# Spreading the small matmuls of the key-norm, triangular-merge and WY steps over the PE column tiles

A Trainium2 kernel in Tile, reviewed for correctness before it was run.

## The reference

~~~python
import jax
import jax.numpy as jnp
from jax import lax
import numpy as np
D_MODEL = 1024
BATCH = 1
SEQ = 512
DEPTH = 1
DEC_BATCH = 8
DEC_SEQ = 8
PAST_LEN = 4096
PAGE_SIZE = 128
N_MEM = 256
CONV_WIDTH = 3
D_CONV = D_MODEL
RWKV_HEAD = 64
RWKV_HEADS = D_MODEL // RWKV_HEAD
D_RWKV = RWKV_HEADS * RWKV_HEAD
DECAY_LORA = 64
ICL_LORA = 64
MEM_HEADS = 4
MEM_HEAD_DIM = D_MODEL // MEM_HEADS
D_MEM = MEM_HEADS * MEM_HEAD_DIM
N_BRANCH = 3
D_SHIFT = 3 * D_RWKV + DECAY_LORA + ICL_LORA
D_IN = 4 * D_CONV + D_SHIFT + D_RWKV + 2 * D_MEM + N_BRANCH * D_MODEL
NORM_EPS = 1e-6
GN_EPS = RWKV_HEAD * 1e-5
kernel_name = 'hybrid_shortconv_rwkv7_memxattn_step'
def _in_split_points():
    sizes = [D_CONV, D_CONV, D_CONV, D_CONV,
             D_SHIFT, D_RWKV,
             D_MEM, D_MEM,
             D_MODEL, D_MODEL, D_MODEL]
    pts = []
    acc = 0
    for s in sizes[:-1]:
        acc += s
        pts.append(acc)
    return pts
def _rmsnorm(x, g):
    xf = x.astype(jnp.float32)
    y = xf * lax.rsqrt(jnp.mean(xf * xf, axis=-1, keepdims=True) + NORM_EPS)
    return (y * g.astype(jnp.float32)).astype(x.dtype)
def _short_conv(u, conv_w, conv_b, conv_state):
    t = u.shape[1]
    ext = jnp.concatenate([conv_state.astype(u.dtype), u], axis=1)
    y = conv_b
    for j in range(CONV_WIDTH):
        y = y + ext[:, j:j + t] * conv_w[j]
    return y, ext[:, t:]
def _wkv_step(S, inp):
    r, w, k, v, kk, a = inp
    sa = jnp.einsum('bhvk,bhk->bhv', S, kk)
    S = (S * w[:, :, None, :] - sa[..., None] * (kk * a)[:, :, None, :]
         + v[..., None] * k[:, :, None, :])
    o = jnp.einsum('bhvk,bhk->bhv', S, r)
    return S, o
def _rwkv7(p, prev_row, wkv_state, mu, w0, w_up, a0, a_up, k_k, k_a, r_k, ln_g, ln_b):
    b, t, _ = p.shape
    pf = p.astype(jnp.float32)
    prev = jnp.concatenate([prev_row[:, None].astype(jnp.float32), pf[:, :-1]], axis=1)
    ps = pf + mu.astype(jnp.float32) * (prev - pf)
    r, k, v, wd, ad = jnp.split(ps, [D_RWKV, 2 * D_RWKV, 3 * D_RWKV, 3 * D_RWKV + DECAY_LORA], axis=-1)
    w_log = -jax.nn.softplus(-(w0 + jnp.tanh(wd) @ w_up)) - 0.5
    decay = jnp.exp(-jnp.exp(w_log))
    a = jax.nn.sigmoid(a0 + ad @ a_up)
    heads = lambda z: z.reshape(b, t, RWKV_HEADS, RWKV_HEAD)
    r, k, v, decay, a = heads(r), heads(k), heads(v), heads(decay), heads(a)
    kk = k * k_k.reshape(RWKV_HEADS, RWKV_HEAD)
    kk = kk * lax.rsqrt(jnp.sum(kk * kk, axis=-1, keepdims=True) + 1e-12)
    k = k * (1.0 + (a - 1.0) * k_a.reshape(RWKV_HEADS, RWKV_HEAD))
    seq = tuple(jnp.moveaxis(z, 1, 0) for z in (r, decay, k, v, kk, a))
    s_final, o = lax.scan(_wkv_step, wkv_state.astype(jnp.float32), seq)
    o = jnp.moveaxis(o, 0, 1)
    mean = jnp.mean(o, axis=-1, keepdims=True)
    var = jnp.mean(jnp.square(o - mean), axis=-1, keepdims=True)
    o = ((o - mean) * lax.rsqrt(var + GN_EPS) * ln_g.reshape(RWKV_HEADS, RWKV_HEAD)
         + ln_b.reshape(RWKV_HEADS, RWKV_HEAD))
    o = o + jnp.sum(r * k * r_k, axis=-1, keepdims=True) * v
    return o.reshape(b, t, D_RWKV), p[:, -1], s_final
def _mem_kv(mem, norm_g, w_kv):
    b, m, _ = mem.shape
    kv = _rmsnorm(mem, norm_g) @ w_kv
    mk, mv = jnp.split(kv, 2, axis=-1)
    return (mk.reshape(b, m, MEM_HEADS, MEM_HEAD_DIM), mv.reshape(b, m, MEM_HEADS, MEM_HEAD_DIM))
def _mem_attention(q, mem_k, mem_v):
    b, t, _ = q.shape
    qh = q.reshape(b, t, MEM_HEADS, MEM_HEAD_DIM).astype(jnp.float32)
    s = jnp.einsum('bthd,bmhd->bhtm', qh, mem_k.astype(jnp.float32)) * (MEM_HEAD_DIM ** -0.5)
    pr = jax.nn.softmax(s, axis=-1)
    o = jnp.einsum('bhtm,bmhd->bthd', pr, mem_v.astype(jnp.float32))
    return o.reshape(b, t, D_MEM)
def _layer(x, conv_state, shift_state, wkv_state, mem_k, mem_v,
           norm_g, w_in, conv_w, conv_b, mu, w0, w_up, a0, a_up, k_k, k_a, r_k,
           ln_g, ln_b, w_branch, w_out):
    xn = _rmsnorm(x, norm_g)
    proj = xn @ w_in
    (h, b_gate, c_gate, g_conv, p_shift, g_rwkv, q_mem, g_mem,
     m_conv, m_rwkv, m_mem) = jnp.split(proj, _in_split_points(), axis=-1)
    y_conv, conv_new = _short_conv(c_gate * h, conv_w, conv_b, conv_state)
    y_conv = b_gate * y_conv * jax.nn.silu(g_conv)
    y_rwkv, shift_new, wkv_new = _rwkv7(p_shift, shift_state, wkv_state, mu, w0, w_up, a0, a_up,
                                        k_k, k_a, r_k, ln_g, ln_b)
    y_rwkv = y_rwkv.astype(x.dtype) * jax.nn.silu(g_rwkv)
    y_mem = _mem_attention(q_mem, mem_k, mem_v).astype(x.dtype) * jax.nn.silu(g_mem)
    merged = (jax.nn.sigmoid(m_conv) * (y_conv @ w_branch[0])
              + jax.nn.sigmoid(m_rwkv) * (y_rwkv @ w_branch[1])
              + jax.nn.sigmoid(m_mem) * (y_mem @ w_branch[2]))
    return x + merged @ w_out, conv_new, shift_new, wkv_new
def setup_inputs(seed: int = 0) -> dict:
    key = jax.random.key(seed)
    ks = jax.random.split(key, 32)
    nrm = lambda k, shape, s: jax.random.normal(k, shape, jnp.float32) * s
    H, N = RWKV_HEADS, RWKV_HEAD
    return {
        'x_prompt': nrm(ks[0], (BATCH, SEQ, D_MODEL), 1.0),
        'x_sample': nrm(ks[1], (DEC_BATCH, DEC_SEQ, D_MODEL), 1.0),
        'mem_prompt': nrm(ks[2], (BATCH, N_MEM, D_MODEL), 1.0),
        'cache_mem_k': nrm(ks[3], (DEPTH, DEC_BATCH, N_MEM, MEM_HEADS, MEM_HEAD_DIM), 1.0),
        'cache_mem_v': nrm(ks[4], (DEPTH, DEC_BATCH, N_MEM, MEM_HEADS, MEM_HEAD_DIM), 1.0),
        'state_conv': nrm(ks[5], (DEPTH, DEC_BATCH, CONV_WIDTH - 1, D_CONV), 1.0),
        'state_shift': nrm(ks[6], (DEPTH, DEC_BATCH, D_SHIFT), 1.0),
        'state_wkv': nrm(ks[7], (DEPTH, DEC_BATCH, H, N, N), 0.3),
        'norm_in': 1.0 + nrm(ks[8], (DEPTH, D_MODEL), 0.02),
        'w_in': nrm(ks[9], (DEPTH, D_MODEL, D_IN), D_MODEL ** -0.5),
        'conv_w': nrm(ks[10], (DEPTH, CONV_WIDTH, D_CONV), CONV_WIDTH ** -0.5),
        'conv_b': nrm(ks[11], (DEPTH, D_CONV), 0.02),
        'shift_mu': jax.random.uniform(ks[12], (DEPTH, D_SHIFT), jnp.float32),
        'decay_w0': jax.random.uniform(ks[13], (DEPTH, D_RWKV), jnp.float32, -4.0, 1.0),
        'decay_up': nrm(ks[14], (DEPTH, DECAY_LORA, D_RWKV), 0.1),
        'icl_a0': nrm(ks[15], (DEPTH, D_RWKV), 0.1),
        'icl_up': nrm(ks[16], (DEPTH, ICL_LORA, D_RWKV), 0.5 * ICL_LORA ** -0.5),
        'k_k': 0.85 + nrm(ks[17], (DEPTH, D_RWKV), 0.05),
        'k_a': 1.0 + nrm(ks[18], (DEPTH, D_RWKV), 0.05),
        'r_k': nrm(ks[19], (DEPTH, H, N), 0.1),
        'ln_x_g': 1.0 + nrm(ks[20], (DEPTH, D_RWKV), 0.02),
        'ln_x_b': nrm(ks[21], (DEPTH, D_RWKV), 0.02),
        'norm_mem': 1.0 + nrm(ks[22], (DEPTH, D_MODEL), 0.02),
        'w_mem_kv': nrm(ks[23], (DEPTH, D_MODEL, 2 * D_MEM), D_MODEL ** -0.5),
        'w_branch': nrm(ks[24], (DEPTH, N_BRANCH, D_CONV, D_MODEL), D_CONV ** -0.5),
        'w_out': nrm(ks[25], (DEPTH, D_MODEL, D_MODEL), D_MODEL ** -0.5),
        'norm_final': 1.0 + nrm(ks[26], (D_MODEL,), 0.02),
    }
def reference(x_prompt, x_sample, mem_prompt, cache_mem_k, cache_mem_v, state_conv, state_shift,
              state_wkv, norm_in, w_in, conv_w, conv_b, shift_mu, decay_w0, decay_up, icl_a0,
              icl_up, k_k, k_a, r_k, ln_x_g, ln_x_b, norm_mem, w_mem_kv, w_branch, w_out,
              norm_final):
    bp = x_prompt.shape[0]
    hp, hs = x_prompt, x_sample
    mk_p, mv_p, conv_p, shift_p, wkv_p = [], [], [], [], []
    conv_s, shift_s, wkv_s = [], [], []
    for l in range(DEPTH):
        lw = (norm_in[l], w_in[l], conv_w[l], conv_b[l], shift_mu[l], decay_w0[l], decay_up[l],
              icl_a0[l], icl_up[l], k_k[l], k_a[l], r_k[l], ln_x_g[l], ln_x_b[l],
              w_branch[l], w_out[l])
        mk, mv = _mem_kv(mem_prompt, norm_mem[l], w_mem_kv[l])
        zc = jnp.zeros((bp, CONV_WIDTH - 1, D_CONV), x_prompt.dtype)
        zs = jnp.zeros((bp, D_SHIFT), x_prompt.dtype)
        zw = jnp.zeros((bp, RWKV_HEADS, RWKV_HEAD, RWKV_HEAD), jnp.float32)
        hp, cp, sp, wp = _layer(hp, zc, zs, zw, mk, mv, *lw)
        hs, cs, ss, ws = _layer(hs, state_conv[l], state_shift[l], state_wkv[l],
                                cache_mem_k[l], cache_mem_v[l], *lw)
        mk_p.append(mk); mv_p.append(mv)
        conv_p.append(cp); shift_p.append(sp); wkv_p.append(wp)
        conv_s.append(cs); shift_s.append(ss); wkv_s.append(ws)
    y_prompt = _rmsnorm(hp, norm_final)
    y_sample = _rmsnorm(hs, norm_final)
    return (y_prompt, y_sample, jnp.stack(mk_p), jnp.stack(mv_p), jnp.stack(conv_p),
            jnp.stack(shift_p), jnp.stack(wkv_p), jnp.stack(conv_s), jnp.stack(shift_s),
            jnp.stack(wkv_s))
_first_inputs = setup_inputs
def setup_inputs(seed=0):
    import zlib
    import numpy as np
    out = dict(_first_inputs(seed))
    spreads = {}
    factors = {}
    for name, (base, spread) in spreads.items():
        noise = np.random.default_rng([zlib.crc32(name.encode()), seed]).standard_normal(out[name].shape)
        drawn = base * np.exp(spread * noise) if base else spread * noise
        out[name] = jnp.asarray(drawn.astype(out[name].dtype))
    for name, factor in factors.items():
        out[name] = (out[name] * factor).astype(out[name].dtype)
    return out
_narrow_inputs = setup_inputs
def setup_inputs(seed=0):
    out = dict(_narrow_inputs(seed))
    wider = {'conv_b': 10.84, 'ln_x_g': 11.19, 'ln_x_b': 10.37, 'norm_mem': 3.17, 'norm_final': 3.14}
    for name, times in wider.items():
        mean = out[name].mean()
        out[name] = (mean + times * (out[name] - mean)).astype(out[name].dtype)
    return out
_drawn_inputs = setup_inputs
def setup_inputs(seed=0):
    import zlib
    import numpy as np
    out = dict(_drawn_inputs(seed))
    spreads = {}
    factors = {}
    for name, (base, spread) in spreads.items():
        noise = np.random.default_rng([zlib.crc32(name.encode()), seed]).standard_normal(out[name].shape)
        drawn = base * np.exp(spread * noise) if base else spread * noise
        out[name] = jnp.asarray(drawn.astype(out[name].dtype))
    for name, factor in factors.items():
        out[name] = (out[name] * factor).astype(out[name].dtype)
    return out
~~~

## The kernel before

This version passed the check below.

Parts that the change does not touch are left out, as marked.

~~~python
from contextlib import ExitStack
import numpy as np
import concourse.bass as bass
import concourse.tile as tile
from concourse import mybir
from concourse._compat import with_exitstack
F32 = mybir.dt.float32
F32R = mybir.dt.float32r
AF = mybir.ActivationFunctionType
ALU = mybir.AluOpType
AX = mybir.AxisListType
PSUM = bass.MemoryType.PSUM
DRAM = bass.MemoryType.DRAM
TICK = [0]
KBUF = (7, 9)
KB = 2
WARM = 12
XS = (2, 3, 5, 6)
AH = 3
LK = 1
XL2 = 4
MLAG = 51
XLAG = 19
CB = 2
MANUAL = {mybir.EngineType.PE}
T = 576
HT = 288
CD = float(np.exp(-0.5))
PCOL = {}
# ... lines 30 to 35 left out
NPAR = _n
CCOL = {}
# ... lines 38 to 41 left out
NCONST = _n
WH, WB, WC, WG, WP, WGR, WQ, WGM, WM = 0, 8, 16, 24, 32, 57, 65, 73, (81, 89, 97)
# ... lines 44 to 47 left out
def sm(t):
    return v3(t)[:, :, 256:288]
def cs(c):
    return slice(c * 64, c * 64 + 64)
def c9(t):
# ... lines 53 to 55 left out
PARTS = ((slice(0, 256), 256), (slice(256, 576), 320))
@with_exitstack
def hybrid_step(ctx, tc, x_nat, x_t, mem_t, w_in, w_br, w_mk, w_mv, w_o, kc, vc, swkv,
# ... lines 59 to 61 left out
    V, S, G, TE, DMA = (nc.vector, nc.scalar, nc.gpsimd, nc.tensor, nc.sync)
# ... lines 63 to 69 left out
    cst = ctx.enter_context(tc.tile_pool(name="cst", bufs=1))
    wp = ctx.enter_context(tc.tile_pool(name="wp", bufs=2))
    keep = ctx.enter_context(tc.tile_pool(name="keep", bufs=1))
    drp = ctx.enter_context(tc.tile_pool(name="drp", bufs=2, space=DRAM))
    pm = ctx.enter_context(tc.tile_pool(name="pm", bufs=2, space=PSUM))
    psd = ctx.enter_context(tc.tile_pool(name="psd", bufs=2, space=PSUM))
    pch = ctx.enter_context(tc.tile_pool(name="pch", bufs=1, space=PSUM))
    NC1 = CCOL["init"][0]
    idt = cst.tile([128, 128], F32, name="idt")
    NX = NC1 - 128
    con = cst.tile([128, NX + 200 + 128 + T // 2], F32, name="con", tag="cx")
    par = cst.tile([128, NPAR], F32, name="par")
    DMA.dma_start(out=par, in_=par_d)
    def cc(n):
        a, b = CCOL[n]
        return con[:, a - 128:b - 128]
# ... lines 86 to 94 left out
    nhalf = cst.tile([128, 16], F32, name="nhalf")
# ... lines 96 to 100 left out
    omm = cst.tile([128, 25], F32, name="omm")
    V.tensor_scalar(omm, pcs("mu"), -1.0, 1.0, op0=ALU.mult, op1=ALU.add)
    w0h = cst.tile([128, 16], F32, name="w0h")
    a, b = PCOL["w0"][0], PCOL["a0"][1]
    V.tensor_scalar(w0h, par[:, a:b], 0.5, None, op0=ALU.mult)
    kah = cst.tile([128, 16], F32, name="kah")
    V.tensor_scalar(kah[:, 0:8], pcs("k_a"), 0.5, None, op0=ALU.mult)
    V.tensor_scalar(kah[:, 8:16], pcs("k_a"), -0.5, 1.0, op0=ALU.mult, op1=ALU.add)
    cvo = cst.tile([128, 8, 18], F32, name="cvo")
    sho = cst.tile([128, 25, 9], F32, name="sho")
    xh = keep.tile([128, 8, T], F32R, name="xh", tag="s1")
    xl = keep.tile([128, 8, T], F32R, name="xl", tag="s2")
    def inv_rms(tr, ntok, half, pool, ones, lags, out):
        nt = (ntok + 127) // 128
        sq = pool.tile([128, ntok], F32, name="sq")
        for k in range(8):
            t = pool.tile([128, ntok], F32, name="xn", bufs=2)
            act(sq if k == 0 else t, tr[k], AF.Square)
            if k:
                tt(V, sq, sq, t, ALU.add)
        yield lags[0]
        z = psd.tile([128, 512], F32, name="s")
        ss = pool.tile([128, nt], F32, name="ss")
        rs = pool.tile([128, nt], F32, name="rs%d" % nt)
        for i in range(nt):
            n = min(128, ntok - i * 128)
            TE.matmul(z[0:n, i:i + 1], sq[:, i * 128:i * 128 + n], ones[:, 0:1], start=True, stop=True)
        nf = ntok // 128
        for q in (slice(0, nf), slice(nf, nt))[:1 + (nt > nf)]:
            n = 128 if q.start == 0 else ntok - nf * 128
            V.tensor_scalar(ss[0:n, q], z[0:n, q], 1.0 / 1024, 1e-6, op0=ALU.mult, op1=ALU.add)
            tt(G, rs[0:n, q], ss[0:n, q], nhalf[0:n, q], ALU.pow)
        dgs = []
        for i in range(nt):
            n = min(128, ntok - i * 128)
            dg = pool.tile([128, 128], F32, name="dg%d" % i)
# ... lines 137 to 139 left out
        bc = [pch.tile([128, 512], F32, name=n) for n in "co"[:ntok // half]]
        for i in range(nt):
            n = min(128, ntok - i * 128)
            t0 = i * 128
            while t0 < i * 128 + n:
                h = t0 // half
                t1 = min(i * 128 + n, (h + 1) * half)
                TE.matmul(bc[h][:, t0 - h * half:t1 - h * half], ones[0:n],
                          dgs[i][0:n, t0 - i * 128:t1 - i * 128], start=True, stop=True)
                t0 = t1
        out += [rs, bc]
    lw = [cst.tile([128, 1024], F32R, name="lw%d" % i) for i in range(2)]
    up, dn = slice(0, 64), slice(64, 128)
    def stacks(out, a, b):
        act(out[0][up], a[up])
# ... lines 155 to 157 left out
    def lora_weights(pool):
        for i in range(2):
            cols = slice(512 * i, 512 * i + 512)
            a, b = (pool.tile([128, 512], F32, name="lt", bufs=4) for _ in range(2))
            DMA.dma_start(out=a, in_=lora_d[:, cols])
# ... lines 163 to 169 left out
    def wload(src, pool=wp, bufs=(3, 3)):
        out = []
        for i in range(2):
            w = pool.tile([128, 512], F32, name="w", bufs=bufs[0])
            DMA.dma_start(out=w, in_=src[:, i * 512:i * 512 + 512])
            h = pool.tile([128, 512], F32R, name="wh", bufs=bufs[1])
            l = pool.tile([128, 512], F32R, name="wl", bufs=bufs[1])
# ... lines 177 to 181 left out
    def mm(src, rh=None, rl=None, n=HT, ps=None, parts=None):
# ... lines 183 to 186 left out
        if ps is None:
            ps = pm.tile([128, 2, 512], F32, name="m")
        for k in range(8):
            h, l = parts[k // 4]
            f = slice(k % 4 * 128, k % 4 * 128 + 128)
            for i, (a, b) in enumerate(((h, rh), (h, rl), (l, rh))):
                for hf in range(nh):
# ... lines 194 to 224 left out
    SLOTS = ("s3", "s3c", "s3d", "s3b")
    with tc.tile_pool(name="xi", bufs=1) as xi:
        mtr = xi.tile([128, 8, 256], F32, name="mtr")
        trs = [keep.tile([128, 2, T], F32, name="tr", tag=t) for t in SLOTS]
        tr = [trs[k // 2][:, k % 2, :] for k in range(8)]
        ones = xi.tile([128, 128], F32, name="ones")
        V.memset(ones, 1.0)
        mh = xi.tile([128, 8, 256], F32R, name="mh")
        ml = xi.tile([128, 8, 256], F32R, name="ml")
# ... lines 234 to 239 left out
        kst = keep.tile([128, 8, 256], F32, name="kst", tag="s4")
        bcs = xi.tile([128, 256], F32, name="bcs")
# ... lines 242 to 244 left out
        def norm_x():
            yield from inv_rms(tr, T, HT, xi, ones, (XLAG, XL2), xrs)
            for k in range(8):
                xn = xi.tile([128, T], F32, name="xn", bufs=2)
# ... lines 249 to 270 left out
        def kv():
            z = psd.tile([128, 512], F32, name="s")
            for _ in range(WARM):
                TE.matmul(z[:, 0:128], ones, ones, start=True, stop=True)
            DMA.dma_start(out=mtr[:, 0], in_=mem_t[:, 0])
            ahead(0)
# ... lines 277 to 283 left out
            for j in range(8):
                if j % 2 == 0:
                    ps = pm.tile([128, 2, 512], F32, name="m")
# ... lines 287 to 290 left out
            pv = [pm.tile([128, 2, 512], F32, name="m") for _ in range(2)]
            for k in range(8):
# ... lines 293 to 300 left out
                for q in range(4):
                    t, n = (q // 2, q % 2) if k == 7 else (q % 2, q // 2)
                    h, l = parts[n]
                    ts = slice(t * 128, t * 128 + 128)
                    for i, (a, b) in enumerate(((mh, h), (mh, l), (ml, h))):
                        TE.matmul(pv[t][:, n, :], a[:, k, ts], b,
                                  start=(k == 0 and i == 0), stop=(k == 7 and i == 2))
                    yield
            for t in range(2):
                st = xi.tile([128, 1024], F32, name="vst")
# ... lines 311 to 317 left out
    def slots(tag, n):
        t = keep.tile([128, n, T], F32, name="t" + tag, tag=tag)
# ... lines 320 to 322 left out
    el = ctx.enter_context(tc.tile_pool(name="el", bufs=1, reuse_waits="tile"))
    def etile(tag, dt=F32, **k):
        return el.tile([128, T], dt, name="e" + tag, tag=tag, **k)
    QT = ("r", "k", "A", "B", "C", "D", "E1", "F")
# ... lines 327 to 334 left out
    with ExitStack() as rctx:
        shf = rctx.enter_context(tc.tile_pool(name="shf", bufs=1, reuse_waits="tile"))
        rw = rctx.enter_context(tc.tile_pool(name="rw", bufs=2, reuse_waits="tile"))
        cvp = rctx.enter_context(tc.tile_pool(name="cvp", bufs=1, reuse_waits="tile"))
        def shift(ps, idx, out, flat=True):
            E = shf.tile([128, 513 + 72], F32, name="E", tag="E")
# ... lines 341 to 352 left out
            if flat:
                out = c9(out)
                stt(out[:, 0:8].rearrange("p (h c) t -> p h (c t)", h=2), ps[:, :, 0:256], om,
                    E[:, 0:512].rearrange("p (h t) -> p h t", h=2), ALU.mult, ALU.add)
            for hf in range(2):
                if not flat:
                    stt(out[:, 4 * hf:4 * hf + 4], c9(ps[:, hf, 0:256]), om,
                        c9(E[:, 256 * hf:256 * hf + 256]), ALU.mult, ALU.add)
                stt(out[:, 8, 32 * hf:32 + 32 * hf].rearrange("p (b t) -> p b t", t=8),
                    ps[:, hf, 256:288].rearrange("p (b t) -> p b t", t=8), om,
                    Es[:, 4 * hf:4 * hf + 4, 0:8], ALU.mult, ALU.add)
        def conv(j):
            U = cvp.tile([128, 514 + 80], F32, name="U")
# ... lines 366 to 369 left out
            c = cvp.tile([128, T], F32, name="c")
# ... lines 371 to 394 left out
            for i in (1, 2):
                stt(pr(y), up(i), w[i], pr(y), ALU.mult, ALU.add)
                for hf in range(2):
                    stt(ys(hf), us(i, hf), w[i], ys(hf), ALU.mult, ALU.add)
            yield "tile"
            ps = yield from mm(w_in[WB + j])
# ... lines 401 to 403 left out
            th = cvp.tile([128, T], F32, name="c")
            act(v3(th), m3(ps), AF.Tanh, scale=0.5)
            stt(v3(th), v3(th), 1.0, m3(ps), ALU.add, ALU.mult)
            tt(G, y, y, th, ALU.mult)
            yield "tile"
        lxt = keep.tile([128, 2, T], F32R, name="lx", tag="s3b")
        lx = [lxt[:, i, :] for i in range(2)]
        xlo = [keep.tile([128, T], F32R, name="xlo", tag="s4b"),
               rw.tile([128, T], F32R, name="xlo1", bufs=1)]
        blkr = rw.tile([128, 128], F32R, name="blkr", bufs=1)
        def lora():
            act(blkr, cc("blk"))
            ps = yield from mm(w_in[WP + 24])
            lor, swp = etile("A"), etile("B")
# ... lines 418 to 425 left out
        sb = rw.tile([128, 2, 128], F32, name="sb", bufs=1)
        G.memset(sb, 0.0)
        zini = rw.tile([108, 352], F32, name="zini", bufs=1)
        S.dma_start(out=zini, in_=const_d[0:108, NC1:NC1 + 352])
        osb = []
        for i in range(2):
            t = rw.tile([128, 5, 2, 64], F32, name="osb%d" % i, bufs=1)
            G.memset(t[64:128, 4], 0.0)
            osb.append(t)
        sel8 = cc("sel").unsqueeze(2).to_broadcast([128, 8, 64])
        def stile():
            return psd.tile([128, 512], F32, name="s")
# ... lines 438 to 442 left out
        HOPU = 6
        HOP = 6
        READY = 56
        INVS = 2
# ... lines 447 to 456 left out
        def prep(p):
            r, k = got[p, 0], got[p, 1]
            fs = slice(p * 128, p * 128 + 128)
            A = etile("A")
            B = etile("B")
            C = etile("C")
            D = etile("D")
            E1 = etile("E1")
            F = etile("F")
            R = etile("R")
            for o, t in ((0, A), (1, B)):
                for hs, n in PARTS:
                    z = stile()
                    TE.matmul(z[:, :n], lw[o][:, fs], lx[o][:, hs], start=True, stop=False)
                    TE.matmul(z[:, :n], lw[o][:, fs], xlo[o][:, hs], start=False, stop=True)
                    act(t[:, hs], z[:, :n], AF.Tanh, scale=0.5, bias=w0h[:, 8 * o + p:8 * o + p + 1])
                yield 5
            act(R, k, AF.Square, scale=pc("k_k", p))
            V.tensor_scalar(A, A, 1.0, None, op0=ALU.add)
            V.tensor_tensor_scan(out=D, data0=rst, data1=A, initial=0.0, op0=ALU.mult, op1=ALU.add)
            yield 5
            tt(V, A, D, A, ALU.subtract)
            act(C, D, AF.Exp, scale=-CD / 2)
            yield 3
            act(D, D, AF.Exp, scale=CD / 2)
            act(F, k, scale=pc("k_k", p))
            act(E1, B, AF.Identity, scale=kah[:, p:p + 1], bias=kah[:, 8 + p:9 + p])
            yield 3
            tt(V, E1, E1, k, ALU.mult)
            act(A, A, AF.Exp, scale=-CD / 2)
            z = stile()
            for c in range(9):
                TE.matmul(z[64:128, 2 * c:2 * c + 2], R[:, cs(c)], cc("blk")[:, 0:128:64], start=True, stop=True)
            rn = rw.tile([128, 9, 2], F32, name="rn", bufs=3)
            rn2 = rn[64:128].rearrange("p c h -> p (c h)")
            V.tensor_scalar(rn2, z[64:128, 0:18], 2.0, 2e-12, op0=ALU.mult, op1=ALU.add)
            V.reciprocal(rn2, rn2)
            yield 5
            while moved[0] < p - 1 or done[0] < p - 1:
                yield 0
            fkb = rw.tile([128, 9, 2, 64], F32, name="fkb", bufs=2)
            fva = fvas[p] = rw.tile([128, 9, 3, 64], F32, name="fva", bufs=2)
            tt(V, fkb[:, :, 0, :], c9(E1), c9(D), ALU.mult)
            tt(G, fva[:, :, 2, :], c9(r), c9(C), ALU.mult)
            tt(V, fva[:, :, 1, :], c9(F), c9(A), ALU.mult)
            tt(V, F, F, D, ALU.mult)
            stt(fkb[:, :, 1, :], c9(B), 1.0, c9(F), ALU.add, ALU.mult)
            pcl = rw.tile([128, 16], F32, name="pcl")
            G.tensor_copy(pcl[:, 0:8], C[:, 0:512].rearrange("p (c t) -> p c t", t=64)[:, :, 63])
            G.tensor_copy(pcl[:, 8:16], C[:, 512:576].rearrange("p (c t) -> p c t", t=8)[:, :, 7])
            yield 8
            def ar(c):
                return fva[:, c, 1:3, :].rearrange("p n t -> p (n t)")
            msk = rw.tile([128, 2, 9, 128], F32, name="msk")
            hr = [slice(64 * h, 64 * h + 64) for h in range(2)]
            for g in range(2):
                zs = [stile(), stile()]
                for i in range(4):
                    c = 4 * g + i
                    for h in range(2):
                        TE.matmul(zs[h][:, i * 128:i * 128 + 128], f2(fkb, c)[hr[h]], ar(c)[hr[h]],
                                  start=True, stop=True)
                for h in range(2):
                    tt(V, msk[:, h, 4 * g:4 * g + 4, :], zs[h].rearrange("p (c t) -> p c t", c=4),
                       cc("mgp").unsqueeze(1).to_broadcast([128, 4, 128]), ALU.mult)
                yield 6
            fks = f2(fkb, 8)
            zs = [stile(), stile()]
            for h in range(2):
                TE.matmul(zs[h][:, 0:128], fks[hr[h]], ar(8)[hr[h]], start=True, stop=True)
            for h in range(2):
                tt(V, msk[:, h, 8, :], zs[h][:, 0:128], cc("mgs"), ALU.mult)
            for h in range(2):
                for e, a in ((V, 0), (G, 64)):
                    mh_ = msk[64:128, h, :, a:a + 64]
                    tt(e, mh_, mh_, rn[64:128, :, h:h + 1].to_broadcast([64, 9, 64]), ALU.mult)
            scr = drp.tile([36, 32, 32], F32, name="scr")
            sco = drp.tile([36, 33, 32], F32, name="sco")
            mu_ = msk.rearrange("p h c t -> p (h c) t")
            for bl in range(2):
                q0 = 64 + 32 * bl
# ... lines 538 to 541 left out
            nin = rw.tile([108, 32, 32], F32, name="nin", bufs=1)
            for q in range(3):
                S.dma_start(out=nin[36 * q:36 * q + 36], in_=scr)
            want[0] = p + 1
            inv_lane.q.append(invert(p, msk, mu_, nin, sco, fkb, fva, pcl, rn))
            while (p, 2) not in got:
                yield 0
# ... lines 549 to 553 left out
            if p == 7:
                orw.extend(slots("s4b", 1))
            for hs, n in PARTS:
                z = stile()
                TE.matmul(z[:, :n], blkr, eh[:, hs], start=True, stop=False)
                TE.matmul(z[:, :n], blkr, el_[:, hs], start=False, stop=True)
                h = int(n > 256)
                tt(V, pr(orw[p])[:, h].rearrange("p (c t) -> p c t", t=64),
# ... lines 562 to 566 left out
        def invert(p, msk, mu_, nin, sco, fkb, fva, pcl, rn):
            yield 28
            zp = pch.tile([128, 512], F32, name="c")
            Z = zp[0:108, 0:352].rearrange("p (m k) -> p m k", k=32)
            tmp = rw.tile([108, 11 * 32], F32, name="tmp", bufs=1)
# ... lines 572 to 585 left out
            for bl in range(2):
                q0 = 64 + 32 * bl
                S.dma_start(out=mu_[q0:q0 + 32, :, 32 * bl:32 * bl + 32],
                              in_=sco[18 * bl:18 * bl + 18, 0:32, :].rearrange("u s t -> s u t"))
            mrg_lane.q.append(merge(p, msk, fkb, fva, pcl, rn, TICK[0] + READY))
        def merge(p, msk, fkb, fva, pcl, rn, ready):
            fks = f2(fkb, 8)
            chk = [None] * 9
            vu = [None] * 9
            def move(g):
                z = stile()
                for i in range(4):
                    TE.transpose(z[:, i * 128:i * 128 + 128], f2(fkb, 4 * g + i), ident)
                t = rw.tile([128, 4, 128], F32, name="chk%d" % g, bufs=1)
                chunk_rows(t, z.rearrange("p (c t) -> p c t", c=4), slice(4 * g, 4 * g + 4))
                chk[4 * g:4 * g + 4] = [t[:, i, :] for i in range(4)]
                yield 5
                z = stile()
                for i in range(4):
                    TE.transpose(z[:, i * 128:i * 128 + 128],
                                 fva[:, 4 * g + i, 0:2, :].rearrange("p n t -> p (n t)"), ident)
                t = rw.tile([128, 4, 128], F32, name="vu%d" % g, bufs=1)
                act(t, z.rearrange("p (c t) -> p c t", c=4))
                vut[g] = t
                vu[4 * g:4 * g + 4] = [t[:, i, :] for i in range(4)]
            def chunk_rows(out, z, cl):
                act(out[0:64], z[0:64])
                n = cl.stop - cl.start
                tt(V, out[64:128].rearrange("p c (h t) -> p c h t", h=2),
                   z[64:128].rearrange("p c (h t) -> p c h t", h=2),
                   rn[64:128, cl, :].unsqueeze(3).to_broadcast([64, n, 2, 64]), ALU.mult)
            def wy(cl):
                n = len(cl)
                za, zw = stile(), stile()
                for i, c in enumerate(cl):
                    for h in range(2):
                        hs = slice(h * 64, h * 64 + 64)
                        TE.matmul(za[64:128, i * 128 + h * 64:i * 128 + h * 64 + 64], msk[0:64, h, c, 0:64],
                                  vu[c][0:64, hs], start=True, stop=True)
                        TE.matmul(zw[64 * h:64 * h + 64, i * 64:i * 64 + 64], vu[c][64:128, hs],
                                  msk[64:128, h, c, 0:64], start=True, stop=True)
                yt = el.tile([128, n, 128], F32, name="yt", tag="v", bufs=2)
                act(yt[64:128], za[64:128, 0:128 * n].rearrange("p (c t) -> p c t", c=n))
                if n == 4:
                    V.tensor_copy(fva[:, cl[0]:cl[0] + 4, 1, :], zw[:, 0:256].rearrange("p (c t) -> p c t", t=64))
                else:
                    V.tensor_copy(rws[:, 0, :], zw[:, 0:64])
                yield 5
                z = stile()
                for i, c in enumerate(cl):
                    for h in range(2):
                        hs = slice(h * 64, h * 64 + 64)
                        TE.matmul(z[64:128, i * 128 + h * 64:i * 128 + h * 64 + 64], msk[64:128, h, c, 0:64],
                                  yt[64:128, i, hs], start=True, stop=True)
                act(vut[cl[0] // 4][64:128], z[64:128, 0:128 * n].rearrange("p (c t) -> p c t", c=n))
                for c in cl:
                    ys[c] = True
            ys = [None] * 9
            vut = [None] * 3
            rws = rw.tile([128, 2, 64], F32, name="rws", bufs=1)
            while prog[0] < 9 * (p - 1) + 4 or (p, 2) not in got:
                yield 0
            yield from move(0)
            while TICK[0] < ready:
                yield 0
            t1 = el.tile([128, 16, 32], F32, name="t1", tag="v", bufs=2)
            for h in range(2):
                V.transpose(t1[64:96, 8 * h:8 * h + 8, :], msk[64:96, h, 0:8, 0:32])
            yield 4
            z = stile()
            for u in range(16):
                h, c = u // 8, u % 8
                TE.matmul(z[96:128, u * 32:u * 32 + 32], msk[64:96, h, c, 32:64], t1[64:96, u, :],
                          start=True, stop=True)
            act(t1[96:128], z[96:128].rearrange("p (u t) -> p u t", u=16))
            yield 5
            z = stile()
            for u in range(16):
                h, c = u // 8, u % 8
                TE.matmul(z[64:96, u * 32:u * 32 + 32], t1[96:128, u, :], msk[96:128, h, c, 32:64],
                          start=True, stop=True)
            for h in range(2):
                V.tensor_copy(msk[64:96, h, 0:8, 32:64],
                              z[64:96, h * 256:h * 256 + 256].rearrange("p (u t) -> p u t", u=8))
            yield 7
            yield from wy([0, 1, 2, 3])
            chain_lane.q.append(chain(p, msk, fva, chk, vu, ys, rws, pcl))
            while prog[0] < 9 * (p - 1) + 8:
                yield 0
            yield from move(1)
            yield 5
            yield from wy([4, 5, 6, 7])
            while snew[0] < p:
                yield 0
            z = stile()
            TE.transpose(z[:, 0:128], fks, ident)
            TE.transpose(z[:, 128:256], fva[:, 8, 0:2, :].rearrange("p n t -> p (n t)"), ident)
            t = rw.tile([128, 2, 128], F32, name="chs", bufs=1)
            z = z[:, 0:256].rearrange("p (c t) -> p c t", c=2)
            chunk_rows(t[:, 0:1], z[:, 0:1], slice(8, 9))
            act(t[:, 1], z[:, 1])
            G.tensor_copy(rws[:, 1, :], fva[:, 8, 2, :])
            chk[8] = t[:, 0, :]
            vu[8] = t[:, 1, :]
            vut[2] = t[:, 1:2]
            yield 6
            yield from wy([8])
            moved[0] = p + 1
        def chain(p, msk, fva, chk, vu, ys, rws, pcl):
            zsb = rw.tile([128, 2, 64], F32, name="zsb", bufs=1)
            def sample_s0():
                z = stile()
                z3 = z[:, 0:128].rearrange("p (n t) -> p n t", n=2)
                for b in range(8):
                    for h in range(2):
                        rows = slice(64 * h, 64 * h + 64)
                        TE.matmul(z3[rows, :, 8 * b:8 * b + 8], S0[rows, cs(b)], rws[rows, :, 8 * b:8 * b + 8],
                                  start=True, stop=True)
                act(zsb, z3)
            ob = osb[p % 2]
            for c in range(9):
                while ys[c] is None:
                    yield 0
                if c == 4:
                    while snew[0] < p:
                        yield 0
                    S0 = rw.tile([128, 512], F32, name="S0", bufs=1)
# ... lines 713 to 720 left out
                if c == g0:
                    po = pch.tile([128, 512], F32, name="o")
                cols = slice((c - g0) * 128, (c - g0) * 128 + 128)
                if c:
                    TE.matmul(po[:, cols], wr.rearrange("p n t -> p (n t)"), cur, start=(c == g0),
                              stop=False, skip_group_check=True)
                    tt(V, vu[c][64:128], po[0:64, cols], vu[c][64:128], ALU.add)
                if 0 < c < 8:
                    act(nxt, cur, scale=pcl[:, c:c + 1])
                yield HOPU
                last = c == 8 or c % 2 == 1
                if last:
                    n = c + 1 - g0
                    for i in range(n):
                        for h in range(2):
                            TE.matmul(po[64:128, i * 128 + h * 64:i * 128 + h * 64 + 64], msk[:, h, g0 + i, 64:128],
                                      vu[g0 + i][:, h * 64:h * 64 + 64], start=False,
                                      stop=(c == 8 and h == 1), skip_group_check=True)
                if c < 8:
                    ps = po[:, 256 + (c - g0) * 128:384 + (c - g0) * 128]
                    TE.matmul(ps, chk[c], vu[c], start=(c == 0), stop=(c % 2 == 1), skip_group_check=True)
                    for h in range(2):
                        rows = slice(64 * h, 64 * h + 64)
                        d = nxt[rows, h * 64:h * 64 + 64]
                        b = ps[rows, h * 64:h * 64 + 64]
                        if c:
                            stt(d, b, pcl[rows, c:c + 1], d, ALU.mult, ALU.add)
                        else:
                            V.tensor_scalar(d, b, pcl[rows, c:c + 1], None, op0=ALU.mult)
# ... lines 750 to 754 left out
            for h in range(2):
                rows = slice(64 * h, 64 * h + 64)
                S.dma_start(out=o_wp[p, rows, :], in_=sb[rows, 0, h * 64:h * 64 + 64])
            done[0] = p + 1
            post_lane.q.append(post(p, S0, vu[8], chk[8], pcl))
        def post(p, S0, vu8, chk8, pcl):
            ms = [rw.tile([128, 8, 64], F32, name="mb", tag="mb", bufs=1),
                  el.tile([128, 8, 64], F32, name="mb1", tag="v", bufs=2)]
# ... lines 763 to 766 left out
            for h in range(2):
                TE.matmul(z[64 * h:64 * h + 64], chk8[:, h * 64:h * 64 + 64], ms[h].rearrange("p b v -> p (b v)"),
                          start=True, stop=True)
            tt(V, S0, z, S0, ALU.add)
            snew[0] = p + 1
            tt(G, S0.rearrange("p (b v) -> p b v", b=8), S0.rearrange("p (b v) -> p b v", b=8),
# ... lines 773 to 776 left out
            st = rw.tile([128, 3, 10], F32, name="st", bufs=1)
            V.tensor_reduce(st[:, 0, :], of, axis=AX.X, op=ALU.add)
            V.tensor_scalar(st[:, 0, :], st[:, 0, :], 1.0 / 64, None, op0=ALU.mult)
            tt(G, of, of, st[:, 0, :].unsqueeze(2).to_broadcast([128, 10, 64]), ALU.subtract)
            yield 1
            sq = rw.tile([128, 10, 64], F32, name="sq", tag="mb", bufs=1)
            act(sq, of, AF.Square)
            V.tensor_reduce(st[:, 1, :], sq, axis=AX.X, op=ALU.add)
            G.tensor_scalar(st[:, 1, :], st[:, 1, :], 1.0 / 64, 64e-5, op0=ALU.mult, op1=ALU.add)
            tt(G, st[:, 2, :], st[:, 1, :], nhalf[:, 0:10], ALU.pow)
            yield 12
# ... lines 788 to 793 left out
            gn = shf.tile([128, T], F32, name="gn", tag="E")
# ... lines 795 to 797 left out
            act(sm(gn), z[:, 0:64].rearrange("p (h t) -> p h t", h=2), AF.Identity, scale=pc("ln_g", p), bias=pc("ln_b", p))
            tt(G, orw[p], orw[p], gn, ALU.add)
        def rwkv_main():
            yield from lora()
# ... lines 802 to 809 left out
            cg = filler()
            more = True
            while True:
                p = n[0] // 2
                if n[1] in fvas:
# ... lines 815 to 821 left out
                elif more:
                    more = False
                    for x in cg:
                        if x == "tile":
                            more = True
                            break
                        yield
# ... lines 829 to 835 left out
    late = ctx.enter_context(tc.tile_pool(name="late", bufs=1, reuse_waits="tile"))
    acc = late.tile([128, 8, T], F32, name="acc")
    def split(ys):
        yh = late.tile([128, 8, T], F32R, name="yh", tag="yh")
        yl = late.tile([128, 8, T], F32R, name="yl", tag="yl")
# ... lines 841 to 844 left out
    def branch(i, yh, yl, first=False, merged=None):
        for j in range(8):
# ... lines 847 to 850 left out
            if first:
                stt(v3(acc[:, j, :]), v3(th), 1.0, m3(ps), ALU.add, ALU.mult)
                continue
            stt(v3(th), v3(th), 1.0, m3(ps), ALU.add, ALU.mult)
            if merged is None:
                tt(G, acc[:, j, :], acc[:, j, :], th, ALU.add)
            else:
                mgh, mgl = merged
                tt(G, th, acc[:, j, :], th, ALU.add)
                act(mgh[j], th, scale=0.5)
                stt(mgl[:, j, :], th, 0.5, mgh[j].bitcast(F32), ALU.mult, ALU.subtract)
    parts = split(yc)
    kvt = []
    def load_kv(h, tag):
        t = keep.tile([128, 2, 2, 256], F32, name="kv", tag=tag)
# ... lines 866 to 870 left out
    kvl = keep.tile([128, 2, 2, 256], F32R, name="kvl", tag=SLOTS[3])
    def stile():
        return psd.tile([128, 512], F32, name="s")
    with ExitStack() as actx:
        wk = actx.enter_context(tc.tile_pool(name="wk", bufs=2, reuse_waits="tile"))
        def softmax(z):
            mx = wk.tile([128, 2, 2], F32, name="mx")
            zz = z.rearrange("p (i m) -> p i m", i=2)
            V.tensor_reduce(mx[:, 0, :], zz, axis=AX.X, op=ALU.max, negate=True)
            pe = el.tile([128, 2, 256], F32, name="pe", tag="R")
            for i in range(2):
                act(pe[:, i, :], zz[:, i, :], AF.Exp, bias=mx[:, 0, i:i + 1], accum_out=mx[:, 1, i:i + 1])
            rc = wk.tile([128, 2], F32, name="rc")
# ... lines 884 to 890 left out
        ql = cst.tile([128, 2, 512], F32R, name="ql", tag="cx")
# ... lines 892 to 904 left out
        def attend_prompt():
# ... lines 906 to 908 left out
            for h in range(4):
# ... lines 910 to 913 left out
                ph = wk.tile([128, 2, 4, 128], F32R, name="ph", bufs=1)
                pl = wk.tile([128, 2, 4, 128], F32R, name="pl", bufs=1)
                for g in range(2):
# ... lines 917 to 933 left out
                    z = z.rearrange("p (m i t) -> p m i t", m=2, i=2)
                    gs = slice(2 * g, 2 * g + 2)
                    act(ph[:, :, gs, :], z)
                    tt(V, pl[:, :, gs, :], z, ph[:, :, gs, :].bitcast(F32), ALU.subtract)
# ... lines 938 to 940 left out
                for d in range(2):
                    z = stile()
                    fs = slice(d * 128, d * 128 + 128)
                    three(z, [((vh[:, mt, fs], vl[:, mt, fs]),
                               (ph[:, mt].rearrange("p i t -> p (i t)"), pl[:, mt].rearrange("p i t -> p (i t)")))
# ... lines 946 to 948 left out
        qb = wk.tile([128, 8, 8, 32], F32, name="qb", bufs=1)
# ... lines 950 to 955 left out
        def attend_sample():
            def cache(src):
                t = wk.tile([128, 1024], F32, name="kb", bufs=KB)
# ... lines 959 to 962 left out
            zs = pch.tile([128, 512], F32, name="c")
# ... lines 964 to 993 left out
            zo = pch.tile([128, 512], F32, name="o")
# ... lines 995 to 1008 left out
            so = el.tile([128, 2, 2, 128], F32, name="so", tag="R")
# ... lines 1010 to 1020 left out
        def first():
            yield from branch(0, *parts, first=True)
            while chain_lane.busy() or post_lane.busy():
                yield
        drive(first())
    def gate(w, ys):
        for j in range(8):
            ps = yield from mm(w_in[w + j])
            th = etile("v", bufs=2)
            act(v3(th), m3(ps), AF.Tanh, scale=0.5)
            stt(v3(th), v3(th), 1.0, m3(ps), ALU.add, ALU.mult)
            stt(ys[j], th, 0.5, ys[j], ALU.mult, ALU.mult)
    drive(gate(WGM, qt))
# ... lines 1034 to 1036 left out
    fin = ctx.enter_context(tc.tile_pool(name="fin", bufs=1, reuse_waits="tile"))
    mgl = fin.tile([128, 8, T], F32R, name="mgl")
# ... lines 1039 to 1041 left out
    def wout(n, lag):
        def place(pool, *parts):
            r = []
            for tag, m in parts:
                t = pool.tile([128, m, 512], F32R, name="wo" + tag, tag=tag)
# ... lines 1047 to 1053 left out
        for k in range(8):
            w = wp.tile([128, 512], F32, name="w", bufs=3)
# ... lines 1056 to 1063 left out
    res = keep.tile([128, 4, 1024], F32, name="res", tag="s1")
    DMA.dma_start(out=res, in_=x_nat[0:512, :].rearrange("(i p) f -> p i f", p=128))
    re2 = keep.tile([128, 4, 1024], F32, name="re2", tag="s2")
# ... lines 1067 to 1069 left out
    fs_ = fin.tile([128, 5, 5], F32, name="fs_")
    for hf in range(2):
        h, l = wo[hf]
        for i in range(5):
# ... lines 1074 to 1078 left out
            for q, (c0, c1) in enumerate(((0, 256), (256, 512)) if last else ((0, 512),)):
                ps = pm.tile([128, 2, 512], F32, name="m")
                for k in range(8):
                    for m, (a, b) in enumerate(((mgh[k], h), (mgh[k], l), (mgl[:, k, :], h))):
                        TE.matmul(ps[0:n, 0, 0:c1 - c0], a[:, i * 128:i * 128 + n], b[k][:, c0:c1],
                                  start=(k == 0 and m == 0), stop=(k == 7 and m == 2))
                hs = slice(hf * 512 + c0, hf * 512 + c1)
                tt(V, y[:, hs], ps[0:n, 0, 0:c1 - c0], y[:, hs], ALU.add)
                act(ot[:, hs], y[:, hs], AF.Square, scale=1.0 / 32, accum_out=f[:, hf + q:hf + q + 1])
                if hf:
                    tt(V, y[:, hs], y[:, hs], nfb[0:n, hs], ALU.mult)
                else:
                    V.tensor_scalar(f[:, 0:1], f[:, 0:1], 1e-6, None, op0=ALU.add)
                    tt(G, y[:, hs], y[:, hs], nfb[0:n, hs], ALU.mult)
            if hf:
# ... lines 1094 to 1128 left out
def kernel(**inputs):
    import concourse.bacc as bacc
    from concourse.bass_utils import run_bass_kernel_spmd
    I = {k: np.asarray(v) for k, v in inputs.items()}
# ... lines 1133 to 1162 left out
    for n in arrays:
        arrays[n] = np.ascontiguousarray(arrays[n])
        args.append(nc.dram_tensor(n + "_in", arrays[n].shape, mybir.dt.from_np(arrays[n].dtype), kind="ExternalInput").ap())
    for n, s in outs.items():
        args.append(nc.dram_tensor(n, s, F32, kind="ExternalOutput").ap())
# ... lines 1168 to 1170 left out
    R = {n: np.asarray(r[n]).reshape(s) for n, s in outs.items()}
# ... lines 1172 to 1187 left out
~~~

## The change

Several short fp32 matmuls in `prep` and `merge` all wrote the same PSUM partitions, so they used one column tile of the PE array and queued behind each other. The change places neighbouring outputs at different start partitions: two 64-row halves for the key norms and the `wy` products, and four 32-row quarters for the 32x32 block products. Independent matmuls can then overlap in the array. The evacuating Vector and Scalar instructions are split by half or quarter, and they move the results back to the SBUF partitions that the later code already expects.

~~~diff
--- before.py
+++ after.py
@@ -485,12 +485,16 @@
             tt(V, E1, E1, k, ALU.mult)
             act(A, A, AF.Exp, scale=-CD / 2)
             z = stile()
             for c in range(9):
-                TE.matmul(z[64:128, 2 * c:2 * c + 2], R[:, cs(c)], cc("blk")[:, 0:128:64], start=True, stop=True)
+                q = 64 * (c % 2)
+                TE.matmul(z[q:q + 64, 2 * c:2 * c + 2], R[:, cs(c)], cc("blk")[:, 0:128:64], start=True, stop=True)
             rn = rw.tile([128, 9, 2], F32, name="rn", bufs=3)
             rn2 = rn[64:128].rearrange("p c h -> p (c h)")
-            V.tensor_scalar(rn2, z[64:128, 0:18], 2.0, 2e-12, op0=ALU.mult, op1=ALU.add)
+            zc = z[:, 0:18].rearrange("p (c h) -> p c h", h=2)
+            for q in range(2):
+                V.tensor_scalar(rn[64:128, q:9:2, :], zc[64 * q:64 * q + 64, q:9:2, :], 2.0, 2e-12,
+                                op0=ALU.mult, op1=ALU.add)
             V.reciprocal(rn2, rn2)
             yield 5
             while moved[0] < p - 1 or done[0] < p - 1:
                 yield 0
@@ -616,29 +620,31 @@
                    rn[64:128, cl, :].unsqueeze(3).to_broadcast([64, n, 2, 64]), ALU.mult)
             def wy(cl):
                 n = len(cl)
                 za, zw = stile(), stile()
+                hr = [slice(64 * h, 64 * h + 64) for h in range(2)]
+                def heads(z, h):
+                    return z[hr[h], 0:64 * n].rearrange("p (c t) -> p c t", c=n)
                 for i, c in enumerate(cl):
+                    ts = slice(i * 64, i * 64 + 64)
                     for h in range(2):
-                        hs = slice(h * 64, h * 64 + 64)
-                        TE.matmul(za[64:128, i * 128 + h * 64:i * 128 + h * 64 + 64], msk[0:64, h, c, 0:64],
-                                  vu[c][0:64, hs], start=True, stop=True)
-                        TE.matmul(zw[64 * h:64 * h + 64, i * 64:i * 64 + 64], vu[c][64:128, hs],
-                                  msk[64:128, h, c, 0:64], start=True, stop=True)
+                        TE.matmul(za[hr[h], ts], msk[0:64, h, c, 0:64], vu[c][0:64, hr[h]], start=True, stop=True)
+                        TE.matmul(zw[hr[h], ts], vu[c][64:128, hr[h]], msk[64:128, h, c, 0:64], start=True, stop=True)
                 yt = el.tile([128, n, 128], F32, name="yt", tag="v", bufs=2)
-                act(yt[64:128], za[64:128, 0:128 * n].rearrange("p (c t) -> p c t", c=n))
+                for h in range(2):
+                    act(yt[64:128, :, hr[h]], heads(za, h))
                 if n == 4:
                     V.tensor_copy(fva[:, cl[0]:cl[0] + 4, 1, :], zw[:, 0:256].rearrange("p (c t) -> p c t", t=64))
                 else:
                     V.tensor_copy(rws[:, 0, :], zw[:, 0:64])
                 yield 5
                 z = stile()
                 for i, c in enumerate(cl):
                     for h in range(2):
-                        hs = slice(h * 64, h * 64 + 64)
-                        TE.matmul(z[64:128, i * 128 + h * 64:i * 128 + h * 64 + 64], msk[64:128, h, c, 0:64],
-                                  yt[64:128, i, hs], start=True, stop=True)
-                act(vut[cl[0] // 4][64:128], z[64:128, 0:128 * n].rearrange("p (c t) -> p c t", c=n))
+                        TE.matmul(z[hr[h], i * 64:i * 64 + 64], msk[64:128, h, c, 0:64],
+                                  yt[64:128, i, hr[h]], start=True, stop=True)
+                for h in range(2):
+                    act(vut[cl[0] // 4][64:128, :, hr[h]], heads(z, h))
                 for c in cl:
                     ys[c] = True
             ys = [None] * 9
             vut = [None] * 3
@@ -652,22 +658,24 @@
             for h in range(2):
                 V.transpose(t1[64:96, 8 * h:8 * h + 8, :], msk[64:96, h, 0:8, 0:32])
             yield 4
             z = stile()
+            def group(u):
+                q, n = 32 * (u % 4), 32 * (u // 4)
+                return z[q:q + 32, n:n + 32]
             for u in range(16):
                 h, c = u // 8, u % 8
-                TE.matmul(z[96:128, u * 32:u * 32 + 32], msk[64:96, h, c, 32:64], t1[64:96, u, :],
-                          start=True, stop=True)
-            act(t1[96:128], z[96:128].rearrange("p (u t) -> p u t", u=16))
+                TE.matmul(group(u), msk[64:96, h, c, 32:64], t1[64:96, u, :], start=True, stop=True)
+            for q in range(4):
+                act(t1[96:128, q:16:4, :], z[32 * q:32 * q + 32, 0:128].rearrange("p (n t) -> p n t", n=4))
             yield 5
             z = stile()
             for u in range(16):
                 h, c = u // 8, u % 8
-                TE.matmul(z[64:96, u * 32:u * 32 + 32], t1[96:128, u, :], msk[96:128, h, c, 32:64],
-                          start=True, stop=True)
-            for h in range(2):
-                V.tensor_copy(msk[64:96, h, 0:8, 32:64],
-                              z[64:96, h * 256:h * 256 + 256].rearrange("p (u t) -> p u t", u=8))
+                TE.matmul(group(u), t1[96:128, u, :], msk[96:128, h, c, 32:64], start=True, stop=True)
+            for q in range(4):
+                V.tensor_copy(msk[64:96, :, q:8:4, 32:64],
+                              z[32 * q:32 * q + 32, 0:128].rearrange("p (h n t) -> p h n t", h=2, n=2))
             yield 7
             yield from wy([0, 1, 2, 3])
             chain_lane.q.append(chain(p, msk, fva, chk, vu, ys, rws, pcl))
             while prog[0] < 9 * (p - 1) + 8:
~~~

## The check

The check is the build for the chip, then a run in the instruction-level simulator with its race detector on. The run must end, and the outputs must be finite and agree with the reference within bounds. The ways it can end:

A. it passes
B. a data race: two accesses to the same memory (SBUF, PSUM or DRAM) that nothing orders, a PSUM bank conflict among them
C. a semaphore race: a wait that different increments can meet, or an increment or clear that is not ordered with a wait and can change what the wait sees
D. deadlock or hang: instructions wait on each other for ever, whether the build finds the cycle, the simulator stops, or the run times out
E. NaN or inf turns up in an output or on the way
F. wrong values: finite, but they differ from the reference by more than the check allows
G. a read of memory that was never written or still holds another tile's data, or an access out of bounds
H. the build refuses the kernel: no space, an operand or instruction that the hardware rules do not allow, or a check of the builder such as low-precision accumulation
I. the chip stops the program with an error

## The review, before the run

**Index maps (highest risk).**

The 32x32 step stores product `u` at `z[32*(u%4):+32, 32*(u//4):+32]`.
- The first drain writes `t1[96:128, q:16:4, :]`, which is u = q, q+4, q+8, q+12. It reads 128 columns split with `n=4`, so block n is u = q+4n. This matches.
- In the second drain u = 8h+c. With c = q+4m, u%4 = q and u//4 = 2h+m, which is the order of `"p (h n t) -> p h n t"` with h=2, n=2. The target `msk[64:96, :, q:8:4, 32:64]` is [32, 2, 2, 32] and takes c in {q, q+4}. Chunk 8 stays untouched, as before.

In `wy`, `za[hr[h], ts]` holds head h of chunk i at columns 64i. `heads(za, h)` is [64, n, 64] and lands in `yt[64:128, :, hr[h]]`, so `yt[64:128, i, hr[h]]` has its old content. The second product into `vut[...]` uses the same map. For `cl=[8]`, n is 1 and `vut[2]` is `t[:, 1:2]`, so the shapes agree. The layout of `zw` is unchanged.

For the key norms, even c go to partitions 0-63 and odd c to 64-127. `q:9:2` gives 0,2,4,6,8 for q=0 and 1,3,5,7 for q=1. These 5 + 4 chunks fill all of `rn2` before `V.reciprocal(rn2, rn2)`.

**Uninitialised reads.** Every drain reads exactly the written rectangle: 128 columns per quarter, 64n per half, and alternate column pairs for the norms. No read touches a half that its chunks did not write.

**PSUM bits and banks.**
- Every changed matmul has `start=True, stop=True`, so no partial sum exists for another start to clear. Clearing changes bits and leaves data, and the old code already issued many starts into one bank.
- The Trainium skill's PSUM page lets different column tiles write one bank together and forbids it to different row tiles. Each bank here sees one row tile: `za` rows 0-63, `zw` rows 64-127, the first `z` of the block step 64-95, the second 96-127.
- Reading quarter 0 while quarter 3 is still being written is excluded, because dependencies are kept per bank within a tensor.
- The split drains of any one tile all run on one engine, so they cannot collide with each other.

**Partition rules.** Starts are 0/32/64/96 for 32 rows and 0/64 for 64 rows. Reading PSUM at one start and writing SBUF at another already occurs in `tt(V, vu[c][64:128], po[0:64, cols], ...)`. Output start 96 and operand start 96 both appear in the old block step. The Trainium skill's TensorE page reports all sixteen 32x32 tile positions in use. None of the new Vector instructions has two SBUF inputs.

**Closures.** `group` reads `z` of `merge` late, so after the second `z = stile()` it addresses the second tile, as wanted. `move` and `wy` have their own `z`, and `heads` takes it as an argument. `q` and `n` inside `group` are local. The removed `hs` has no remaining use in `wy`.

**Slots and hangs.** The number and order of `stile()` calls, the `v` tag tiles and the `yield`s are unchanged. `za` and `zw` still take both `psd` slots and are released after their drains, before the next `z` is needed. Extra drain instructions only lengthen the ACT and DVE streams.

**WAR on `msk` and `t1`.** PE reads `msk[64:96, h, c, 32:64]` in the first loop. The copy that overwrites it depends on the second loop, which depends on `t1[96:128]` and so on the first. `wy` reads `msk` afterwards as an ordinary tracked dependency.

**Numerics.** The operands and the contraction of every product are the same; only the placement differs. `2*z + 2e-12` is unchanged.

**Least trusted place.** The stepped slices whose length is not a multiple of the step (`q:9:2`, `q:16:4`, `q:8:4`) deserve the least trust, both for their count and for overlap tracking on strided writes. The old `0:128:64` shows stepping works but divides evenly. Ordinary slice semantics give the right counts, and a floor in `q:16:4` would fail on shape at build.

Chances: A 0.91, B 0.02, C 0.005, D 0.01, E 0.005, F 0.02, G 0.01, H 0.015, I 0.005.

Forecast: A

## The result

The version passed the check. It also gave the right result on a Trainium2 chip.

## An earlier try

An earlier version of this change failed with a data race:

~~~text
PsumBankConflict: PSUM bank conflict (core 0): PE WRITE(s_1325) and the earlier PE WRITE(s_1325) both use PSUM bank 4, partitions 0-31, and nothing orders them: the earlier instruction is PE instruction #605 and engine PE is only synchronized with PE instructions through #589. PSUM collision: two Tensor Engine matmuls from different row tiles (stationary operands at SBUF partitions 0 and 64, tiling mode 64x128) write the same PSUM bank quadrant (partitions 0-127 and 0-127) without ordering. The PE array runs different row tiles of one tiling mode concurrently; on trn2 this is NRT error 1004 (PSUM_COLLISION) at 4 or more fp32 columns per matmul and silently wrong sums at 1-2 columns. Order the two with a semaphore wait, or put them on different banks. (neuron-cc's scheduler fences such pairs, in a pass concourse does not run; Tile serializes the accesses to each PSUM bank.)
Prior Instruction I-1326 :  PE Matmult wait:S[DVE_49]>=133 out=[dt.float32@s_1325_set:[[512, 128], [1, 128]]] in=[dt.float32@fva_1218_set+1600:[[1728, 64], [1, 128]], dt.float32@fkb_1217_set+1024:[[1152, 64], [1, 128]]] start_tensor_calc=True stop_tensor_calc=True tile_size=(64, 128) tile_position=(0, 0) 
[cut]
~~~

From that version to this one:

~~~diff
--- before.py
+++ after.py
@@ -519,23 +519,23 @@
                     c = 4 * g + i
                     for h in range(2):
                         TE.matmul(zs[h][:, i * 128:i * 128 + 128], f2(fkb, c)[hr[h]], ar(c)[hr[h]],
                                   start=True, stop=True)
                 for h in range(2):
                     tt(V, msk[:, h, 4 * g:4 * g + 4, :], zs[h].rearrange("p (c t) -> p c t", c=4),
                        cc("mgp").unsqueeze(1).to_broadcast([128, 4, 128]), ALU.mult)
                 yield 6
             fks = f2(fkb, 8)
-            z = stile()
+            zs = [stile(), stile()]
             for h in range(2):
-                TE.matmul(z[:, h * 128:h * 128 + 128], fks[hr[h]], ar(8)[hr[h]], start=True, stop=True)
-            tt(V, msk[:, :, 8, :], z[:, 0:256].rearrange("p (h t) -> p h t", h=2),
-               cc("mgs").unsqueeze(1).to_broadcast([128, 2, 128]), ALU.mult)
+                TE.matmul(zs[h][:, 0:128], fks[hr[h]], ar(8)[hr[h]], start=True, stop=True)
+            for h in range(2):
+                tt(V, msk[:, h, 8, :], zs[h][:, 0:128], cc("mgs"), ALU.mult)
             for h in range(2):
                 for e, a in ((V, 0), (G, 64)):
                     mh_ = msk[64:128, h, :, a:a + 64]
                     tt(e, mh_, mh_, rn[64:128, :, h:h + 1].to_broadcast([64, 9, 64]), ALU.mult)
             scr = drp.tile([36, 32, 32], F32, name="scr")
             sco = drp.tile([36, 33, 32], F32, name="sco")
             mu_ = msk.rearrange("p h c t -> p (h c) t")
             for bl in range(2):
                 q0 = 64 + 32 * bl
~~~

## Which parts matter

Each of these was run through the same check:

- the change without its part at lines 489 to 492 (from `TE.matmul(z[64:128, 2 * c:2 * c + 2], R[:, cs(c)], cc("blk")[:, 0:128:`) of the kernel before: passed the check
- the change without its part at lines 637 to 640 (from `hs = slice(h * 64, h * 64 + 64)`) of the kernel before: passed the check

## Why

**What the earlier try decides.** The same spread of outputs failed while chunk 8 in `prep` used one bank for both heads.
- The prior instruction in the message reads `fkb` at offset 1024. One `fkb` row is 9·2·64 = 1152 elements and a chunk is 128, so this is chunk 8. Its partition tile is (0, 0), so it is head 0.
- Its `fva` offset is 1600 = 8·192 + 64, which is `ar(8)`.
- The other matmul has its stationary operand at partition 64, so it is a second row tile. Both write partitions 0-127 of one bank, at columns 0-127 and 128-255.
- Disjoint columns do not help. The message shows that issue order on PE gave no ordering: PE was synchronized only through #589, and the earlier matmul is #605.

In this version `zs = [stile(), stile()]` gives each head its own bank, and that was the only difference between the two versions. The change as printed keeps these lines.

**Why the spread outputs do not repeat this.** Each spread bank receives one row tile, and only the column tile varies.
- Norms: `R[:, cs(c)]` contracts over all 128 rows.
- First `wy` product: `za` is fed from `msk[0:64, ...]` and `zw` from `vu[c][64:128, ...]`. These are two row tiles, and `za, zw = stile(), stile()` puts them in two banks.
- Second `wy` product: both operands start at 64.
- Block step: the first `z` is fed from partitions 64-95 and the second from 96-127. They are separate tiles, and the second product needs `t1[96:128]`, which is drained from the first.

The likely slip lies in `wy`. `za` and `zw` now each need 64n columns, 256 for four chunks, so both would fit one 512-column bank. Sharing it would put row tiles 0 and 64 on the same quadrants, which is the earlier fault (not run).

**Why the values are right.**
- `group(u)` places u at partition 32·(u%4), column 32·(u//4). The drain `t1[96:128, q:16:4, :]` takes u = q+4n, the same map.
- The second drain reads n as (h, m) with c = q+4m and writes `msk[64:96, :, q:8:4, 32:64]`. A map changed on only one side could permute the blocks silently (not run).
- `heads(za, h)` and `heads(z, h)` read only the 64n columns that head h wrote. Keeping the old read of `z[64:128, 0:128 * n]` would, for four chunks, have reached unwritten columns 256-511 (not run).
- For the norms, `q:9:2` takes five even chunks from partitions 0-63 and four odd ones from 64-127. Together they fill `rn2`, which is `rn[64:128]`, before `V.reciprocal(rn2, rn2)`.
- Every changed matmul has `start=True, stop=True`, so no open sum can lose its written bits.

**What the runs with a part left out show.** The version without the norm part passed, and so did the version without the second `wy` product's part. Neither part is needed for the pass, and the other parts do not depend on them.

**What stays open.** The 32-row block step and the first `wy` product were not left out separately. No run shows whether the single-bank form of chunk 8 would also fail without the spread. No timing is shown, so the overlap that the change aims at is unproven here.

## On a chip

A simulator pass leaves open how real column tiles behave when they write one bank at the same time, and whether they overlap enough to save time. The PSUM page of the Trainium skill says that different column tiles may write disjoint partitions of one bank at the same time, and the reported Trainium2 run gave the right result. Nothing shown settles the speed.

## The review in hindsight

The forecast of a pass was right. The deciding step was "Each bank here sees one row tile", checked against the rule that column tiles may share a bank and row tiles may not. That is the rule the earlier try broke. The review covered it, although it ranked the index maps as the highest risk.

The list after that sentence is incomplete. It leaves out the norm tile and the second `wy` tile. Both are safe: `R[:, cs(c)]` uses all 128 rows, and `msk[64:128, h, c, 0:64]` with `yt[64:128, i, hr[h]]` is one row tile at 64. The review did treat `za` and `zw` as two banks with one row tile each, but it did not say that putting both in one bank would be a fault.

The stepped slices named as least trusted held up. The earlier try points to row tiles per bank as the more delicate property.

## What to carry to other kernels

When small matmuls are moved around the PE array, list for every PSUM bank the start partition and row count of the stationary operand and the output quadrants of each matmul. Different column tiles may write disjoint partitions of one bank, but two row tiles of one tiling mode on the same bank and quadrant need an ordering wait or an explicit drain between them, or separate banks, even at disjoint columns and on the same engine. Check unchanged neighbouring matmuls too, and then check that each drain reads exactly the rectangle its matmuls wrote, with the same index map.
